# A change to a kernel

A Trainium2 kernel in raw Bass. Each change is traced through the code before it is run; then its result is given, and at the end why.

## The inputs

From the reference program:

~~~python
D_MODEL = 1024
BATCH = 1
SEQ = 256
DEPTH = 1
GRID_W = 64
CTX_LEN = 256
D_MIX = D_MODEL
D_FOURIER = D_MIX // 4
FOURIER_GROUPS = 4
D_FG = D_FOURIER // FOURIER_GROUPS
HEAD_DIM = 64
NA_HEADS = (D_MIX // 2) // HEAD_DIM
D_NA = NA_HEADS * HEAD_DIM
D_CONV = D_MIX - D_FOURIER - D_NA
CONV_WIDTH = 3
D_IN_PROJ = D_FOURIER + 3 * D_NA + 3 * D_CONV
NA_KH = 8
NA_KW = 16
NA_QB = 16
NA_KB = 32
N_GROUPS = 4
EXPERTS_PER_GROUP = 8
N_EXPERTS = N_GROUPS * EXPERTS_PER_GROUP
TOP_K = 2
D_EXPERT = 512
EPS = 1e-6
NEG_INF = -1e30
DEPTH_2 = 4
N_HEADS = D_MODEL // HEAD_DIM
SWA_KV_HEADS = max(1, N_HEADS // 8)
N_MIXERS = 3
SB_BLOCK = 128
MOBA_BLOCK = 256
MOBA_TOPK = 3
MOBA_QCHUNK = 16
SWA_WINDOW = 128
ROPE_THETA = 10000.0
D_FF = -(-8 * D_MODEL // (3 * 256)) * 256
_drawn_inputs = setup_inputs
def setup_inputs(seed=0):
    out = dict(first_inputs(seed))
    for name, value in second_inputs(seed + 1).items():
        if name != "x":
            out[name + "_2"] = value
    return out
def setup_inputs(seed=0):
    import zlib
    import numpy as np
    out = dict(_drawn_inputs(seed))
    spreads = {}
    factors = {'norm2': 2.68,
     'rpb': 8.0,
     'b_rg': 8.0,
     'b_re': 5.396,
     'norm_gain_2': 4.065,
     'moba_qk_gain_2': 8.0,
     'swa_qk_gain_2': 8.0,
     'swa_sinks_2': 200.0}
    for name, (base, spread) in spreads.items():
        noise = np.random.default_rng([zlib.crc32(name.encode()), seed]).standard_normal(out[name].shape)
        drawn = base * np.exp(spread * noise) if base else spread * noise
        out[name] = __import__('jax').numpy.asarray(drawn.astype(out[name].dtype))
    for name, factor in factors.items():
        out[name] = (out[name] * factor).astype(out[name].dtype)
    return out
~~~

## The kernel

This version passes the check below. Parts that the changes do not touch are left out, as marked.

~~~python
from contextlib import ExitStack
import numpy as np
import concourse.bass as bass
from concourse import mybir
F32 = mybir.dt.float32
F32R = mybir.dt.float32r
ALU = mybir.AluOpType
ACT = mybir.ActivationFunctionType
AX = mybir.AxisListType
P = 128
D = 1024
KT = D // P
T = 256
TT = T // P
HD = 64
# ... lines 16 to 30 left out
RING = 3
SLOT = 4096
# ... lines 33 to 63 left out
FIRST = {}
_at = 0
for _name, _n, _ in PHASES:
    FIRST[_name] = _at
    _at += _n
def build(nc, ins, out):
    layers = range(LAYERS)
    ctx = ExitStack()
    with ctx:
        offset = {}
# ... lines 74 to 85 left out
        xT = sb("xT", [P, KT, T])
        xsq = sb("xsq", [P, KT, T])
        xn = sb("xn", [P, KT, T])
        hT = sb("hT", [P, KT, T])
        rinv = sb("rinv", [P, T])
        mixT = sb("mixT", [P, KT, T])
        work = sb("work", [P, 3, 4 * 2 * T])
# ... lines 93 to 115 left out
        bank = [ctx.enter_context(nc.psum_tensor(f"bank{i}", [P, 512], F32)) for i in range(8)]
        def cst(name, lo=0, n=None):
            a, b = CONST[name]
            return const[:, a + lo:(a + lo + n) if n else b]
# ... lines 120 to 160 left out
        full = split_views(ring, xsq, xn, hT, mixT, work, qk, qn, qr, vv)
        part = split_views([as_parts(f"ring{s}", [P, SLOT]) for s in range(RING)],
# ... lines 163 to 172 left out
        part["xsq"], part["hT"], part["hid"] = tiles_at("xsq", KT), tiles_at("hT", KT), tiles_at("work", FT)
        part["hid_hi"] = [tiles_at(n, 2) for n in ("qk", "qn", "qr")] + [tiles_at(n, KT)[:, 2 * c:2 * c + 2, :] for n in ("xn", "hT") for c in range(4)]
        mix_hi, mix_lo = tiles_at("work", KT, 2 * KT * T), tiles_at("mixT", KT)
# ... lines 176 to 180 left out
        second_gu_hi = [nc.alloc_sbuf_tensor_at(f"second_gu_hi{f}", [P, KT, P], F32R, offset=offset["work"] + 4 * (2 * KT * T + f * KT * P))[:, :, :]
                        for f in range(2)]
        gained_hi, gained_lo = tiles_at("work", KT), tiles_at("work", KT, KT * T)
# ... lines 184 to 199 left out
        ctxT = ada_ring[1][:, KT * T:2 * KT * T].rearrange("p (k t) -> p k t", k=KT)
# ... lines 201 to 203 left out
        used = [sem(f"used{s}") for s in range(RING)]
# ... lines 205 to 215 left out
        sq_ready, ssq_done, ln_ms, rinv_ready, xn_ready, h_ready = (
            sem(n) for n in ("sq_ready", "ssq_done", "ln_ms", "rinv_ready", "xn_ready", "h_ready"))
        y_done, x_done = sem("y_done"), sem("x_done")
        pool_made, row_made, half_copied = (sem(n) for n in ("pool_made", "row_made", "half_copied"))
        mix_pe, mix_dve, dft_act = (sem(n) for n in ("mix_pe", "mix_dve", "dft_act"))
        na = {n: sem("na_" + n) for n in (
            "qk_proj", "qk_ready", "v_ready", "scores", "s_ready", "step", "m_ready", "e_ready", "p_ready",
            "t_done", "pt_act", "o_done", "q_landed", "k_landed", "q_used", "row_ready", "row_done", "vt_ready", "ada_ready")}
# ... lines 224 to 240 left out
        w_hi, w_lo, h_hi, h_lo, f_hi, f_lo, tile_done = (
            sem(n) for n in ("w_hi", "w_lo", "h_hi", "h_lo", "f_hi", "f_lo", "tile_done"))
# ... lines 243 to 247 left out
        def split_count(i, step, down=False):
            return (GU + KT) * i + (GU if down else 0) + step
        def wait_chunk(eng, n, r=0):
            eng.wait_ge(landed[n % RING], 16 * (n // RING + 1) + 16 * r)
        def wait_used(eng, n, r=0):
            eng.wait_ge(used[n % RING], n // RING + 1 + r)
# ... lines 254 to 271 left out
        def gu_hi(step, f):
            if step == 0:
                return first_gu_hi[f] if f < 2 else w_out_hi[f - 2]
            return second_gu_hi[f] if step == 1 and f < 2 else part["whi"][f]
        def down_hi(step, f):
# ... lines 277 to 283 stand in the diff
            with eng.If(fits == 1):
                packed()
                if rest:
# ... lines 287 to 340 left out
        def ada_buffer(m):
            return flat(work)[:, 4 * 2 * T:] if m == SPARE else ada_ring[ada_slot(ada_place(m))][:, :]
# ... lines 343 to 368 left out
                wait_used(eng, piece_chunk(layer, p))
            else:
                eng.wait_ge(piece_used, PIECES * 3 // 4 * split_before(layer) + p // 4 * 3 + p % 4 + 1)
# ... lines 372 to 377 stand in the diff
        ctx_tiles = nc.alloc_sbuf_tensor_at("ctx_parts", [P, 2, KT, T], F32R, offset=offset["ada_ring1"])
        x_parts, ctx_parts = (part["xsq"], part["hT"]), (ctx_tiles[:, 1, :, :], ctx_tiles[:, 0, :, :])
        vt = gact[0][:, :, :].rearrange("p a n -> p (a n)")
        def tiles_in(name, n):
            return nc.alloc_sbuf_tensor_at(name + "_tiles", [P, n, T], F32R, offset=offset[name])[:, :, :]
# ... lines 383 to 386 left out
        x_hi, x_lo = (t.rearrange("p k t -> p (k t)") for t in x_parts)
        out_hi = [[w_pair_hi[0].rearrange("p k n -> p (k n)"), w_pair_hi[1].rearrange("p k n -> p (k n)"),
                   w_pair_hi[2].rearrange("p k n -> p (k n)"), x_hi[:, 0:KT * P]],
                  [nc.alloc_sbuf_tensor_at("out_hi4", [P, KT * P], F32R, offset=offset["qk"])[:, :], x_lo[:, 0:KT * P],
                   nc.alloc_sbuf_tensor_at("out_hi5", [P, KT * P], F32R, offset=offset["gact1"])[:, :], x_lo[:, KT * P:2 * KT * P]]]
        @block.sync
        def _(sp):
            sp.dma_start(vec[:, :], ins["vec"]).then_inc(loaded, 16)
            const_first, const_rest = const[:, 0:N_FIRST], const[:, N_FIRST:]
            between = [((const_first, ins["const"][:, 0:N_FIRST], const_loaded), (xT[:, :, :], ins["xT"], const_loaded)),
                       (),
                       ((ada_ring[2][:, :], ins["ada_last"], head_loaded),)]
            behind = [(ctxT, ins["ctxT"], ctx_loaded), (const_rest, ins["const"][:, N_FIRST:], rest_loaded), (wf[:, :, :], ins["wf"], side_loaded),
                      (bias, ins["bias"], bias_loaded), (wr[:, :, :], ins["wr"], side_loaded)]
            for name, count, width in PHASES:
# ... lines 402 to 406 left out
                if name == "ada_head":
                    for step in range(count):
                        load(step, 0)
                        for dst, src, landed_in in between[step]:
                            sp.dma_start(dst, src).then_inc(landed_in, 16)
# ... lines 412 to 418 left out
                elif name == "na":
                    for j in range(NA_PAIRS):
                        def pair_weights(x, landed_in):
                            if x == 2 or j == 0:
                                wait_used(sp, n0 + 3 * j - RING)
                            else:
                                sp.wait_ge(na["qk_proj"] if x else na["q_used"], j)
# ... lines 426 to 435 left out
                elif name == "out_0":
# ... lines 437 to 439 left out
                    sp.wait_ge(na["q_used"], NA_PAIRS)
                    piece(0, na["q_landed"])
                    piece(3, na["q_landed"])
                    sp.wait_ge(na["qk_proj"], NA_PAIRS)
# ... lines 444 to 454 left out
                if name == "mix":
                    for dst, src, landed_in in behind:
                        sp.dma_start(dst, src).then_inc(landed_in, 16)
            sp.wait_ge(x_done, KT * (2 + 2 * LAYERS) - 1)
            sp.dma_start(out[:, 0:KT - 1, :], xT[:, 0:KT - 1, :]).then_inc(stored, 16)
            sp.wait_ge(x_done, KT * (2 + 2 * LAYERS))
            sp.dma_start(out[:, KT - 1:KT, :], xT[:, KT - 1:KT, :]).then_inc(stored, 16)
            sp.wait_ge(stored, 32)
        @block.gpsimd
        def _(pool):
# ... lines 465 to 482 left out
            pool.wait_ge(mix_pe, 3)
# ... lines 484 to 508 left out
                    for m in range(12 * (i + 1) + 1, 12 * (i + 2)):
                        chunk(m)
# ... lines 511 to 521 stand in the diff
                pe.wait_ge(sq_added, (KT - 2) * (e - 4))
                mm(b[:, 0:T], cst("ones"), xsq[:, 0, :], start=True, stop=False)
                idle_products(between, bank[0][:, T:2 * T])
                pe.wait_ge(sq_ready, tiles_before(e) + KT)
                mm(b[:, 0:T], cst("ones"), xsq[:, KT - 1, :], start=False, stop=True).then_inc(ssq_done, 1)
                idle_products(behind, bank[0][:, T:2 * T])
            def idle_products(n, dst):
                for _ in range(n):
                    mm(dst, cst("ones"), const[:, 0:T], start=True, stop=True)
            def norm_twice():
                pe.wait_ge(pool_made, 2)
                for k in range(KT):
                    pe.wait_ge(sq_ready, KT * 3 + k + 1)
                    a = mm(bank[3][:, 0:T], cst("ones"), xsq[:, k, :], start=k == 0, stop=k == KT - 1)
                    b = mm(bank[2][:, 0:T], norm_sq[:, k, :], xsq[:, k, :], start=k == 0, stop=k == KT - 1)
                a.then_inc(ssq_done, 1)
                b.then_inc(ssq_done, 1)
            def project(dst, w, lo, h, ready=None):
                for k in range(KT):
                    if ready is not None:
                        pe.wait_ge(h_ready, ready + k + 1)
                    m = mm(dst, w[:, k, lo:lo + P], h[:, k, :], start=k == 0, stop=k == KT - 1)
                return m
            def rows(dst, w, lo, n, h, t0=0, t1=TT, ready=None):
                for t in range(t0, t1):
                    for k in range(KT):
                        if ready is not None and t == t0:
                            pe.wait_ge(h_ready, ready + k + 1)
                        m = mm(dst[:, t, :], h[:, k, t * P:(t + 1) * P], w[:, k, lo:lo + n], start=k == 0, stop=k == KT - 1)
                return m
            def split_product(dst, w, x, start, stop, shared=False):
                for a, b in ((0, 0), (0, 1), (1, 0)):
                    m = mm(dst, w[a], x[b], start=start and (a, b) == (0, 0), stop=stop and a == 1, skip_group_check=shared)
                return m
            def wide_product(dst, w, x, start, stop):
# ... lines 557 to 562 left out
            def chunk3(n, cols):
                return slot(n)[:, 0:KT * cols].rearrange("p (k n) -> p k n", k=KT)
# ... lines 565 to 575 left out
            def out_low(i, f, k0, k1):
# ... lines 577 to 580 left out
                if k1 == KT:
                    m.then_inc(y_done if f < 3 else used[n % RING], 1)
            def out_proj(i):
# ... lines 584 to 593 left out
                for f in range(4):
# ... lines 595 to 598 left out
                    m.then_inc(y_done if f < 3 else used[n % RING], 1)
# ... lines 600 to 603 left out
            def mix_out(d, k0, k1):
# ... lines 605 to 608 left out
                for step in range(k0, k1):
# ... lines 610 to 612 left out
                    if step == 0:
                        pe.wait_ge(h_lo, 2 * KT + 5)
                    elif step == KT - 1:
                        pe.wait_ge(h_lo, 2 * KT + 6)
# ... lines 617 to 636 left out
            def ada(n, dst, r=0):
                wait_chunk(pe, n, r)
                four_tiles(dst, c_wide, chunk3(n, 512)).then_inc(used[n % RING], 1)
# ... lines 640 to 644 left out
            def sum_rows(m, dst):
                pe.wait_ge(ada_sum, sums_before(m) + KT)
                for q in range(4):
                    r = mm(dst[32 * q:32 * q + 32, :], cst("ones", 0, 32), ada_buffer(m)[:, q * T:(q + 1) * T], start=True, stop=True)
# ... lines 649 to 662 left out
            norm(0)
# ... lines 664 to 671 left out
            for c in range(2):
                m = mm(bank[6 + c][:, :], cst("ones"), c_spread[:, 512 * c:512 * (c + 1)], start=True, stop=True)
            m.then_inc(na["row_done"], 1)
            n = FIRST["mix"]
            wait_chunk(pe, n)
            rows(bank[0][:, :].rearrange("p (t n) -> p t n", t=TT), chunk3(n, 512), 0, T, hT, ready=0).then_inc(mix_pe, 1)
# ... lines 678 to 692 stand in the diff
            for c in range(2):
                for t in range(TT):
                    m = mm(bank[4 + c][:, :], f3[:, t, c * P:(c + 1) * P], cst("dft", t * 2 * T, 2 * T), start=t == 0, stop=t == TT - 1)
            m.then_inc(mix_pe, 1)
            n0 = FIRST["na"]
            def pair_project(dst, x, j, tokens, ready=None):
                pe.wait_ge(attn_lo, 3 * j + x + 1)
                lo = w_pair_lo[x].rearrange("p (k n) -> p k n", k=KT)
                for k in range(KT):
                    if ready is not None:
# ... lines 703 to 716 stand in the diff
                for k in range(2):
                    m = mm(bank[4 + f][:, 0:T], wf[:, k, f * P:(f + 1) * P], prob[:, k, 0:T], start=k == 0, stop=k == 1)
            m.then_inc(mix_pe, 1)
            pe.wait_ge(mix_dve, 1)
            def na_pair(j, first, last):
                if not first and not last:
                    pair_project(bank[0][:, 0:T], 0, j, x_parts).then_inc(na["q_used"], 1)
                    pair_project(bank[0][:, T:2 * T], 1, j, x_parts)
                    pair_project(bank[2][:, 0:T], 1, j, ctx_parts).then_inc(na["qk_proj"], 1)
                if not last:
                    if not first:
                        pe.wait_ge(na["v_ready"], j)
                    pair_project(bank[1][:, 0:T], 2, j, x_parts)
# ... lines 730 to 741 left out
                if not last:
                    pair_project(bank[1][:, T:2 * T], 2, j, ctx_parts).then_inc(used[n0 % RING], 1)
# ... lines 744 to 775 left out
            for d in range(KT):
# ... lines 777 to 779 left out
                elif d % 4 == 3:
                    m.then_inc(used[(FIRST["out_0"] + d // 4) % RING], 1)
            norm(2)
            group_rows(0, "norm2", 0, 1)
            for k in range(KT):
                pe.wait_ge(h_ready, KT * 2 + k + 1)
# ... lines 786 to 799 left out
            mm(bank[0][:, 2 * E:3 * E], cst("ones"), sel[:, 1, :], start=False, stop=True, skip_group_check=True).then_inc(ranked, 1)
# ... lines 801 to 867 left out
            def expert(e, h, p):
                pe.wait_ge(comb_sel, e + 1)
                mm(bank[3][:, 0:T], cst("ones")[0:E, :], comb_e[:, 0:T], start=True, stop=True).then_inc(comb_bc, 1)
                w_gu = [expert_chunk(c, h, p).rearrange("p (k n) -> p k n", k=4) for c in range(2)]
# ... lines 872 to 899 left out
            def rest():
                idle_products(5, bank[0][:, T:2 * T])
                norm_twice()
                for i in layers:
# ... lines 904 to 911 left out
                    def sb_values(c):
                        for kk in range(4):
# ... lines 914 to 917 left out
                            for k in range(2):
                                at = 2 * kk + k
                                if c == 0:
                                    pe.wait_ge(h_hi, split_norms(i, False) + at + 1)
# ... lines 922 to 925 left out
                                if c == 0:
                                    pe.wait_ge(h_lo, split_norms(i, False) + at + 1)
                                for t in range(TT):
                                    m = mm(bank[(1, 4)[c] + t][:, :], part["hT"][:, at, t * P:(t + 1) * P], hi[:, k, :], start=False, stop=at == KT - 1)
                            m.then_inc(piece_used if kk < 3 else used[piece_chunk(i, p) % RING], 1)
                    def sb_queries(j):
                        for f in range(2):
# ... lines 933 to 939 left out
                            m.then_inc(piece_used if p % 4 < 3 else used[piece_chunk(i, p) % RING], 1)
# ... lines 941 to 997 left out
                    def moba_project(g, x, f, k0=0, k1=KT):
# ... lines 999 to 1010 left out
                        if k1 == KT:
                            m.then_inc(piece_used if p % 4 < 3 else used[piece_chunk(i, p) % RING], 1)
# ... lines 1013 to 1078 left out
                    def swa_keys():
# ... lines 1080 to 1083 left out
                        project(bank[0][:, T:2 * T], w, P, hT).then_inc(sw["k_proj"], 1)
                        rows(bank[1][:, 0:T].rearrange("p (t n) -> p t n", t=TT), w, 2 * P, P, hT).then_inc(used[n % RING], 1)
                        pe.wait_ge(sw["squared"], 1)
                        mm(bank[2][:, :], cst("headones"), xsq[:, 0:2, :], start=True, stop=True).then_inc(sf["ssum"], 1)
                    def swa_query(j, k0, k1):
# ... lines 1089 to 1094 left out
                        if k1 == KT:
                            m.then_inc(used[n % RING] if j % 4 == 3 else sf["qk_proj"], 1)
                    def swa_square_sum(j):
                        pe.wait_ge(sw["squared"], j + 2)
                        mm(bank[2][:, 0:T], cst("headones"), xsq[:, 0, :], start=True, stop=True).then_inc(sf["ssum"], 1)
# ... lines 1100 to 1166 left out
                    out_proj(i)
                    n0 = FIRST[f"gu_{i}"]
                    def gate_up(step):
# ... lines 1170 to 1179 stand in the diff
                    def first_w(f, k):
                        return gu_hi(0, f)[:, k, :], part["w_gu"](n0, f)[:, k, :]
                    def shift_product():
                        for k in range(KT):
                            for half in range(2):
# ... lines 1185 to 1191 stand in the diff
                            if k == KT - 1:
                                shift_product()
                            pe.wait_ge(h_lo, split_norms(i, True) + k + 1)
# ... lines 1195 to 1201 stand in the diff
                                m = wide_product(bank[f], first_w(f, k), (part["xsq"][:, k, :], part["hT"][:, k, :]), k == 0, k == KT - 1)
                                if k == KT - 1:
                                    m.then_inc(tile_done if f < 3 else used[n0 % RING], 1)
# ... lines 1205 to 1209 left out
                    def down(step, r):
# ... lines 1211 to 1214 left out
                        for f in range(4):
                            def operands(k):
                                at = (k - parts[f]) * P
                                return (down_hi(step, f)[:, at:at + P], part["w_down"](n, f)[:, at:at + P],
                                        (part["hid_hi"][k // 2][:, k % 2, :], part["hid"][:, k, :]))
                            if step < KT - 1:
                                pe.wait_ge(w_hi, down_split(i, step, f) + 4 * RING * r)
# ... lines 1222 to 1226 left out
                            pe.wait_ge(w_lo, down_split(i, step, f) + 4 * RING * r)
                            for k in range(parts[f], parts[f + 1]):
# ... lines 1229 to 1231 left out
                                else:
                                    m = split_product(b[:, 0:T], (hi, lo), x, k == 0, k == FT - 1)
                            m.then_inc(tile_done if f < 3 else used[n % RING], 1)
# ... lines 1235 to 1238 left out
        def _(act):
            A = nc.scalar.activation
            def copy(o, i):
                return nc.scalar.copy(o, i)
# ... lines 1243 to 1246 left out
            def norm(e, src, ready, out_t, g, shift, between=None, high=None, early=None, middle=None, mods=2):
                for k in range(KT):
                    if k == KT - 2 and early:
                        early()
                    if ready:
                        act.wait_ge(ready[0], ready[1] + (k + 1) * ready[2])
                    A(xsq[:, k, :], src[:, k, :], ACT.Square).then_inc(sq_ready, 1)
                if between:
                    between()
                act.wait_ge(ssq_done, e + 1)
                A(lnms, norm_bank(e)[:, 0:T], ACT.Ln, scale=1.0 / D, bias=cst("eps")).then_inc(ln_ms, 1)
                act.wait_ge(ln_ms, e + 1)
                A(rinv[:, :], lnms, ACT.Exp, scale=-0.5).then_inc(rinv_ready, 1)
                act.wait_ge(mods_ready, mods)
                for k in range(KT):
                    act.wait_ge(xn_ready, tiles_before(e) + k + 1)
                    if k == 2 and middle:
                        middle()
                    if high is not None:
                        A(part["xsq"][:, k, :], xn[:, k, :], ACT.Identity, bias=shift(k)).then_inc(h_hi, 1)
                    else:
                        A(out_t[:, k, :], xn[:, k, :], ACT.Identity, scale=g(k), bias=shift(k)).then_inc(h_ready, 1)
# ... lines 1269 to 1277 left out
                    m = copy(row_out(c), four_of(group_bank(place, c)))
                m.then_inc(ada_taken, 1)
            def gcol(i):
# ... lines 1281 to 1289 stand in the diff
                act.wait_ge(ln_ms, e + 1)
                A(rinv2[e], qn[:, T:2 * T], ACT.Exp, scale=-0.5).then_inc(rinv_ready, 1)
            def modulated(e, dst, g, shift):
                for k in range(KT):
# ... lines 1294 to 1305 stand in the diff
            modulated(1, hcT, gcol(1), scol(modc, 0))
            def cast_pair(j, x):
                if x < 2:
# ... lines 1309 to 1312 left out
            def cast_out(c, p):
# ... lines 1314 to 1316 left out
                    wait_chunk(act, FIRST["out_0"])
                elif p == 1:
                    act.wait_ge(na["k_landed"], 16 * (NA_PAIRS + 1))
# ... lines 1320 to 1327 stand in the diff
                act.wait_ge(h_ready, KT + k + 1)
                copy(ctx_parts[0][:, k, :], hcT[:, k, :]).then_inc(h_hi, 1)
            for x in range(2):
                cast_pair(0, x)
            act.wait_ge(mix_pe, 3)
# ... lines 1333 to 1335 left out
            act.wait_ge(mix_pe, 4)
            copy(prob[:, 0, 0:T], bank[6][:, 0:T])
            copy(prob[:, 1, 0:T], bank[7][:, 0:T]).then_inc(dft_act, 1)
            act.wait_ge(mix_pe, 5)
            copy(mixT[:, 0, :], bank[4][:, 0:T])
            copy(mixT[:, 1, :], bank[5][:, 0:T]).then_inc(dft_act, 1)
            def na_pair(j, first, last):
# ... lines 1343 to 1349 left out
                if j == 2:
                    copy(first_hi, mixT[:, 0:2, :]).then_inc(h_hi, 1)
                    act.wait_ge(mix_dve, 1)
                    copy(conv_hi, mixT[:, 6:8, :]).then_inc(h_hi, 1)
# ... lines 1354 to 1368 left out
                if not last:
                    act.wait_ge(na["qk_proj"], j + 1)
# ... lines 1371 to 1393 left out
                if not first:
# ... lines 1395 to 1397 left out
                    copy(mixed_hi[1 + j], bank[3][:, 0:T]).then_inc(h_hi, 1)
# ... lines 1399 to 1445 left out
            def cast_piece(i, p):
# ... lines 1447 to 1450 left out
                copy(piece_hi[p % 3], full["w_piece"](piece_chunk(i, p), p % 4)).then_inc(attn_hi, 1)
            for k in range(KT):
# ... lines 1453 to 1455 left out
                A(xsq[:, k, :], xT[:, k, :], ACT.Square).then_inc(sq_ready, 1)
# ... lines 1457 to 1465 left out
            for k in range(KT):
                act.wait_ge(xn_ready, KT * 3 + k + 1)
                A(part["xsq"][:, k, :], xn[:, k, :], ACT.Identity, bias=mod[:, k:k + 1]).then_inc(h_hi, 1)
            for i in layers:
# ... lines 1470 to 1477 left out
                def cast_out(c, f):
# ... lines 1479 to 1481 left out
                    copy(w_out_hi[f], full["w_gu"](n, f)).then_inc(attn_hi, 1)
# ... lines 1483 to 1531 left out
                def moba_square(g, x):
                    wait_piece_used(act, i, V_PIECES + 4 * g + 2 * x + 1)
                    A(four_sq, bank[x][:, :], ACT.Square).then_inc(sf["squared"], 1)
# ... lines 1535 to 1600 left out
                def swa_raw(j):
# ... lines 1602 to 1606 left out
                    A(xsq[:, 0, :], bank[j % 2][:, 0:T], ACT.Square).then_inc(sw["squared"], 1)
# ... lines 1608 to 1615 left out
                def swa():
                    act.wait_ge(sw["k_proj"], 1)
                    copy(k_raw, bank[0][:, :])
                    A(xsq[:, 0:2, :], pair_of(bank[0]), ACT.Square).then_inc(sw["squared"], 1)
# ... lines 1620 to 1648 left out
                def split(step, r, f, down=False):
# ... lines 1650 to 1653 left out
                    elif down and step == 1 and f == 0:
                        act.wait_ge(tile_done, 3 * split_count(i, GU))
# ... lines 1656 to 1659 left out
                    elif f < 3:
                        act.wait_ge(tile_done, 3 * split_count(i, step - 1, down) + f + 1 + 3 * RING * r)
                    else:
                        wait_used(act, n - 1, r)
                    if not down and step == 2 and f < 2:
                        act.wait_ge(h_lo, split_norms(i, True) + 2 * KT)
                    copy(down_hi(step, f) if down else gu_hi(step, f), (full["w_down"] if down else full["w_gu"])(n, f)).then_inc(w_hi, 1)
                def half(step, f):
                    if f < 3:
                        act.wait_ge(tile_done, 3 * split_count(i, step) + f + 1)
# ... lines 1670 to 1694 left out
                def square(k):
                    act.wait_ge(x_done, KT * (2 + 2 * i) + k + 1)
                    A(xsq[:, k, :], xT[:, k, :], ACT.Square).then_inc(sq_ready, 1)
                def gained(k):
                    A(gained_hi[:, k, :], xT[:, k, :], ACT.Identity, scale=gain[:, 2, k:k + 1]).then_inc(h_hi, 1)
# ... lines 1700 to 1726 left out
                for k in range(KT):
                    act.wait_ge(xn_ready, tiles_before(5 + 2 * i) + k + 1)
                    A(part["xsq"][:, k, :], xn[:, k, :], ACT.Identity, bias=shift2[:, k:k + 1]).then_inc(h_hi, 1)
# ... lines 1730 to 1736 left out
                def hidden(p):
                    act.wait_ge(ffn_hid, GU * i + p + 1)
                    copy(part["hid_hi"][p], hid[:, 2 * p:2 * p + 2, :]).then_inc(f_hi, 1)
# ... lines 1740 to 1765 left out
        def _(dve):
# ... lines 1767 to 1773 left out
            def normalise(e):
                dve.wait_ge(rinv_ready, e + 1)
                for k in range(KT):
                    V.tensor_tensor(xn[:, k, :], xT[:, k, :], rinv[:, :], ALU.mult).then_inc(xn_ready, 1)
# ... lines 1778 to 1783 left out
            def split_tiles(before, mod, shift, scaled, middle=None):
                for k in range(3):
                    scaled(k).then_inc(xn_ready, 1)
                for k in range(KT):
                    dve.wait_ge(h_hi, before + k + 1)
                    V.scalar_tensor_tensor(part["hT"][:, k, :], xn[:, k, :], mod[:, shift + k:shift + k + 1], part["xsq"][:, k, :].bitcast(F32),
                                           ALU.add, ALU.subtract).then_inc(h_lo, 1)
# ... lines 1791 to 1795 left out
            def update(c, f, n, a, g):
# ... lines 1797 to 1802 left out
                if c == 0:
                    V.scalar_tensor_tensor(xT[:, d, :], bank[(4 + d) % 8][:, T:2 * T], mod[:, g * KT + d:g * KT + d + 1], xT[:, d, :],
                                           ALU.mult, ALU.add).then_inc(half_added, 1)
                    dve.wait_ge(half_added, (4 + KT - 1) * (a - 1) + d + 1)
                V.scalar_tensor_tensor(xT[:, d, :], bank[(4 + d) % 8][:, 0:T], mod[:, g * KT + d:g * KT + d + 1], xT[:, d, :],
                                       ALU.mult, ALU.add).then_inc(x_done, 1)
            def add_squares(e, k0, k1):
                for k in range(k0, k1):
                    dve.wait_ge(sq_ready, tiles_before(e) + k + 1)
                    if k > 1:
                        dve.wait_ge(sq_added, (KT - 2) * (e - 5) + k - 1)
                    V.tensor_tensor(xsq[:, 0, :], xsq[:, 0, :], xsq[:, k, :], ALU.add).then_inc(sq_added, 1)
            def normalise_in(e, src):
                dve.wait_ge(rinv_ready, e + 1)
                for k in range(KT):
                    if e == 1:
                        dve.wait_ge(h_ready, k + 1)
                    V.tensor_tensor(xn[:, k, :], src[:, k, :], rinv2[e], ALU.mult).then_inc(xn_ready, 1)
# ... lines 1821 to 1824 left out
            for n in range(N_HEAD):
                if n == 2:
                    normalise_in(0, xT)
# ... lines 1828 to 1835 left out
            then(V.tensor_tensor(modc[:, :], m2[:, :, 1], vc("b_ada", 0, 2 * KT), ALU.add), "mods")
            V.scalar_tensor_tensor(gain[:, 0, :], mod[:, KT:2 * KT], 1.0, vc("norm1"), ALU.add, ALU.mult)
            V.scalar_tensor_tensor(gain[:, 1, :], modc[:, KT:2 * KT], 1.0, vc("norm1"), ALU.add, ALU.mult).then_inc(mods_ready, 1)
# ... lines 1839 to 1844 stand in the diff
                V.tensor_tensor(w_pair_lo[x], w_pair[x], w_pair_hi[x].rearrange("p k n -> p (k n)").bitcast(F32), ALU.subtract).then_inc(attn_lo, 1)
            for k in range(KT):
# ... lines 1847 to 1857 stand in the diff
            for f in range(2):
                tap = [vc("w_conv", 3 * f + t, 1) for t in range(3)]
                then(V.tensor_scalar(cv[:, f, :], ch[:, f, :], tap[1], None, ALU.mult), "mods")
                then(V.scalar_tensor_tensor(cv[:, f, 1:T], ch[:, f, 0:T - 1], tap[0], cv[:, f, 1:T], ALU.mult, ALU.add), "mods")
                then(V.scalar_tensor_tensor(cv[:, f, 0:T - 1], ch[:, f, 1:T], tap[2], cv[:, f, 0:T - 1], ALU.mult, ALU.add), "mods")
            V.tensor_tensor(mixT[:, 6:8, :], cv[:, :, :], bank[1][:, :].rearrange("p (t n) -> p t n", t=2), ALU.mult).then_inc(mix_dve, 1)
            def low_out(c, step):
                p = OUT_PIECES[step]
                dve.wait_ge(attn_hi, 3 * NA_PAIRS + 4 * c + step + 1)
                V.tensor_tensor(part["w_piece"](FIRST["out_0"] + c, p), full["w_piece"](FIRST["out_0"] + c, p), out_hi[c][p].bitcast(F32),
                                ALU.subtract).then_inc(attn_lo, 1)
            def low_mixed(j):
                if j == 2:
                    for k, hi, done in ((0, first_hi, 2), (6, conv_hi, 3)):
                        dve.wait_ge(h_hi, 2 * KT + done)
                        V.tensor_tensor(mix_lo[:, k:k + 2, :], mixT[:, k:k + 2, :], hi.bitcast(F32), ALU.subtract).then_inc(h_lo, 1)
                dve.wait_ge(h_hi, 2 * KT + j + (2 if j > 1 else 0))
                V.tensor_tensor(mix_lo[:, 1 + j, :], bank[3][:, 0:T], mixed_hi[1 + j].bitcast(F32), ALU.subtract).then_inc(h_lo, 1)
# ... lines 1876 to 1878 left out
            def ada_dots(j, q0, q1):
                for q in range(q0, q1):
# ... lines 1881 to 1885 left out
                    if q % 4 == 3:
                        m.then_inc(used[n % RING], 1)
# ... lines 1888 to 1895 left out
                    V.tensor_reduce(stat[:, 0, :], soft[:, :, :], AX.X, ALU.max).then_inc(na["step"], 1)
# ... lines 1897 to 2009 left out
            V.tensor_tensor(R(0, G), lg, B(S(0), G), ALU.subtract).then_inc(hot_ready, 1)
# ... lines 2011 to 2018 left out
            V.tensor_tensor(S(7), S(6), S(4), ALU.subtract).then_inc(top_ready, 1)
# ... lines 2020 to 2108 left out
            for i in layers:
# ... lines 2110 to 2114 left out
                def low_out(c, f):
                    n = FIRST[f"out_{i + 1}"] + c
                    dve.wait_ge(attn_hi, out_splits(i) + 4 * c + f + 1)
                    V.tensor_tensor(part["w_gu"](n, f), full["w_gu"](n, f), w_out_hi[f][:, :, :].bitcast(F32),
                                    ALU.subtract).then_inc(attn_lo, 1)
                def low_mix(k, j, at):
                    dve.wait_ge(k["o_ready"], j)
                    V.tensor_tensor(mix_lo[:, at, :], bank[3][:, 0:T], mix_hi[:, at, :].bitcast(F32), ALU.subtract).then_inc(o_low, 1)
# ... lines 2123 to 2126 left out
                def sb():
# ... lines 2128 to 2138 left out
                    for j in range(PAIRS + 1):
# ... lines 2140 to 2160 left out
                        if j >= 1:
                            dve.wait_ge(sk["sp_high"], base + j)
                            V.tensor_tensor(sp_lo, soft_l[:, 2:4, :], sp_hi.bitcast(F32), ALU.subtract).then_inc(sk["sp_low"], 1)
# ... lines 2164 to 2264 left out
                def swa_maxima(j):
# ... lines 2266 to 2276 left out
                    V.tensor_tensor(stat[:, 4, :], vc("sinks", 4 * j, 4), stat[:, 0, :], ALU.subtract).then_inc(sf["sink_in"], 1)
# ... lines 2278 to 2332 left out
                def gained_low(k):
                    dve.wait_ge(h_hi, split_norms(i, True) + k + 1)
                    V.scalar_tensor_tensor(gained_lo[:, k, :], xT[:, k, :], gain[:, 2, k:k + 1], gained_hi[:, k, :].bitcast(F32),
                                           ALU.mult, ALU.subtract).then_inc(h_lo, 1)
                def split(step, r, f, down=False):
                    n = FIRST[f"down_{i}" if down else f"gu_{i}"] + step
                    if down:
# ... lines 2340 to 2346 stand in the diff
                    dve.wait_ge(half_copied, halves_copied(i, step, f))
                    V.tensor_tensor(gu_sums(step, f), bank[f][:, 0:T], gu_sums(step, f), ALU.add).then_inc(gu_sum, 1)
                def product(step):
# ... lines 2350 to 2361 left out
                def scale_gate():
                    dve.wait_ge(tile_done, 3 * split_count(i, 0) + 1)
# ... lines 2364 to 2373 left out
                dve.wait_ge(h_hi, split_norms(i, True) + 1)
                V.tensor_tensor(shift_parts[:, :, 1], mods(i)[:, 3 * KT:4 * KT], shift_parts[:, :, 0].bitcast(F32), ALU.subtract)
# ... lines 2376 to 2399 left out
                def hidden(p):
                    dve.wait_ge(f_hi, GU * i + p + 1)
                    two = slice(2 * p, 2 * p + 2)
                    V.tensor_tensor(part["hid"][:, two, :], hid[:, two, :], part["hid_hi"][p].bitcast(F32), ALU.subtract).then_inc(f_lo, 1)
# ... lines 2404 to 2446 left out
def constants():
# ... lines 2448 to 2479 left out
    norm = 1.0 / np.sqrt(T * HD)
# ... lines 2481 to 2567 left out
~~~

## The check

Each version is built for the chip and then run in the instruction-level simulator with its race detector on. The run must end, and the outputs must be finite and agree with the reference within bounds. A version can fail by a data race, a semaphore race, a deadlock, NaN or inf, wrong values, a read of memory that it has not written, or a refusal by the build. The simulator fills memory that was never written with NaN and refuses most reads of bytes that still belong to an earlier tile.

## Change 1, to the kernel above

~~~diff
--- before.py
+++ after.py
@@ -277,7 +277,7 @@
             return first_down_hi if (step, f) == (0, 0) else part["whd"][f]
         DOWN_ORDER = (0, 2, 3, 1)
         def down_split(i, step, f):
-            return 4 * split_count(i, step, True) + (DOWN_ORDER.index(f) if step == 0 else f) + 1
+            return MIX_SPLITS + 4 * split_count(i, step, True) + (DOWN_ORDER.index(f) if step == 0 else f) + 1
         def moe_branches(eng, expert, packed, before=None, last=None, rest=None):
             eng.wait_ge(win_ready, 1)
             fits = eng.value_load(win[0:1, 0:1], min_val=0, max_val=1)
@@ -372,6 +372,9 @@
         def epoch(layer):
             kind = KINDS[layer] == "sb"
             return PAIRS * sum((KINDS[i] == "sb") == kind for i in range(layer))
+        mix_w_hi = [nc.alloc_sbuf_tensor_at(f"mix_w_hi{f}", [P, KT, P], F32R, offset=offset["work"] + 4 * f * KT * P)[:, :, :] for f in range(4)]
+        ctx_sq = mixT
+        MIX_SPLITS = 4
         w_pair = [full["w_piece"](FIRST["na"], x) for x in range(3)]
         w_pair_lo = [part["w_piece"](FIRST["na"], x) for x in range(3)]
         w_pair_hi = [part["whi"][0], part["whi"][1], w_out_hi[0]]
@@ -511,11 +514,11 @@
         @block.tensor
         def _(pe):
             mm = nc.tensor.matmul
-            def norm(e):
+            def norm(e, sq=xsq):
                 b = norm_bank(e)
                 for k in range(KT):
                     pe.wait_ge(sq_ready, tiles_before(e) + k + 1)
-                    m = mm(b[:, 0:T], cst("ones"), xsq[:, k, :], start=k == 0, stop=k == KT - 1)
+                    m = mm(b[:, 0:T], cst("ones"), sq[:, k, :], start=k == 0, stop=k == KT - 1)
                 m.then_inc(ssq_done, 1)
             def norm_of_sums(e, between=0, behind=0):
                 b = norm_bank(e)
@@ -678,15 +681,21 @@
             project(bank[1][:, 0:T], chunk3(n, 512), 256, hT)
             project(bank[1][:, T:2 * T], chunk3(n, 512), 384, hT).then_inc(used[n % RING], 1)
             pe.wait_ge(ln_ms, 1)
-            norm(1)
+            norm(1, ctx_sq)
             n += 1
-            wait_chunk(pe, n)
+            def mix_product(dst, f):
+                pe.wait_ge(w_lo, f + 1)
+                for k in range(KT):
+                    if f == 0:
+                        pe.wait_ge(h_lo, k + 1)
+                    m = split_product(dst, (mix_w_hi[f][:, k, :], part["w_gu"](n, f)[:, k, :]), (x_parts[0][:, k, :], x_parts[1][:, k, :]), k == 0, k == KT - 1)
+                return m
             pe.wait_ge(mods_ready, 1)
-            project(bank[2][:, 0:T], chunk3(n, 512), 0, hT)
-            project(bank[2][:, T:2 * T], chunk3(n, 512), 128, hT).then_inc(mix_pe, 1)
+            mix_product(bank[2][:, 0:T], 0)
+            mix_product(bank[2][:, T:2 * T], 1).then_inc(mix_pe, 1)
             pe.wait_ge(rinv_ready, 2)
-            project(bank[3][:, 0:T], chunk3(n, 512), 256, hT)
-            project(bank[3][:, T:2 * T], chunk3(n, 512), 384, hT).then_inc(used[n % RING], 1)
+            mix_product(bank[3][:, 0:T], 2)
+            mix_product(bank[3][:, T:2 * T], 3).then_inc(used[n % RING], 1)
             pe.wait_ge(dft_act, 1)
             pe.wait_ge(rest_loaded, 16)
             f3 = qr[:, :].rearrange("p (t n) -> p t n", t=TT)
@@ -703,14 +712,14 @@
                         pe.wait_ge(h_lo, ready + k + 1)
                     m = split_product(dst, (w_pair_hi[x][:, k, :], lo[:, k, :]), tuple(t[:, k, :] for t in tokens), k == 0, k == KT - 1)
                 return m
-            pair_project(bank[0][:, 0:T], 0, 0, x_parts, KT).then_inc(na["q_used"], 1)
+            pair_project(bank[0][:, 0:T], 0, 0, x_parts).then_inc(na["q_used"], 1)
             pair_project(bank[0][:, T:2 * T], 1, 0, x_parts)
             pe.wait_ge(dft_act, 3)
             for c in range(2):
                 mm(bank[6 + c][:, 0:T], cst("cd"), soft[:, c, 0:T], start=True, stop=False)
                 m = mm(bank[6 + c][:, 0:T], cst("sd"), soft[:, c, T:2 * T], start=False, stop=True)
             m.then_inc(mix_pe, 1)
-            pair_project(bank[2][:, 0:T], 1, 0, ctx_parts).then_inc(na["qk_proj"], 1)
+            pair_project(bank[2][:, 0:T], 1, 0, ctx_parts, KT).then_inc(na["qk_proj"], 1)
             pe.wait_ge(dft_act, 4)
             pe.wait_ge(side_loaded, 32)
             for f in range(2):
@@ -1170,10 +1179,10 @@
                         n = n0 + step
                         for f in range(4):
                             pe.wait_ge(gu_sum, 4 * (GU * i + step - 1) + f + 1)
-                            pe.wait_ge(w_hi, 4 * split_count(i, step) + f + 1)
+                            pe.wait_ge(w_hi, MIX_SPLITS + 4 * split_count(i, step) + f + 1)
                             for k in range(KT):
                                 high_product(bank[f], gu_hi(step, f)[:, k, :], (part["xsq"][:, k, :], part["hT"][:, k, :]), k == 0)
-                            pe.wait_ge(w_lo, 4 * split_count(i, step) + f + 1)
+                            pe.wait_ge(w_lo, MIX_SPLITS + 4 * split_count(i, step) + f + 1)
                             for k in range(KT):
                                 m = low_product(bank[f], part["w_gu"](n, f)[:, k, :], (part["xsq"][:, k, :], part["hT"][:, k, :]), k == KT - 1)
                             m.then_inc(tile_done if f < 3 else used[n % RING], 1)
@@ -1185,7 +1194,7 @@
                                 mm(bank[0][:, 0:2], first_w(0, k)[half], shift_parts[:, k, :], start=(k, half) == (0, 0), stop=(k, half) == (KT - 1, 1))
                     def gained_gate():
                         pe.wait_ge(x_done, KT * (2 + 2 * i) + 5)
-                        pe.wait_ge(w_lo, 4 * split_count(i, 0) + 1)
+                        pe.wait_ge(w_lo, MIX_SPLITS + 4 * split_count(i, 0) + 1)
                         for k in range(KT):
                             if k == KT // 2 + 1:
                                 norm_of_sums(5 + 2 * i)
@@ -1195,7 +1204,7 @@
                             m = split_product(bank[5][:, 0:T], first_w(0, k), (gained_hi[:, k, :], gained_lo[:, k, :]), k == 0, k == KT - 1, True)
                         m.then_inc(tile_done, 1)
                     def first_gate_up():
-                        pe.wait_ge(w_lo, 4 * split_count(i, 0) + 4)
+                        pe.wait_ge(w_lo, MIX_SPLITS + 4 * split_count(i, 0) + 4)
                         for k in range(KT):
                             pe.wait_ge(h_lo, split_norms(i, True) + KT + k + 1)
                             for f in range(1, 4):
@@ -1281,9 +1290,9 @@
                 return lambda k: gain[:, i, k:k + 1]
             def scol(t, lo):
                 return lambda k: t[:, lo + k:lo + k + 1]
-            def squares(src):
+            def squares(src, sq):
                 for k in range(KT):
-                    A(xsq[:, k, :], src[:, k, :], ACT.Square).then_inc(sq_ready, 1)
+                    A(sq[:, k, :], src[:, k, :], ACT.Square).then_inc(sq_ready, 1)
             def inverse(e):
                 act.wait_ge(ssq_done, e + 1)
                 A(qn[:, T:2 * T], bank[3][:, 0:T], ACT.Ln, scale=1.0 / D, bias=cst("eps")).then_inc(ln_ms, 1)
@@ -1294,12 +1303,18 @@
                     act.wait_ge(xn_ready, KT * e + k + 1)
                     A(dst[:, k, :], xn[:, k, :], ACT.Identity, scale=g(k), bias=shift(k)).then_inc(h_ready, 1)
             act.wait_ge(const_loaded, 32)
-            squares(xT)
+            squares(xT, xsq)
             inverse(0)
             act.wait_ge(mods_ready, 1)
             modulated(0, hT, gcol(0), scol(mod, 0))
+            for k in range(KT):
+                copy(x_parts[0][:, k, :], hT[:, k, :]).then_inc(h_hi, 1)
+            n = FIRST["mix"] + 1
+            wait_chunk(act, n)
+            for f in range(4):
+                copy(mix_w_hi[f], full["w_gu"](n, f)).then_inc(w_hi, 1)
             act.wait_ge(ctx_loaded, 16)
-            squares(ctxT)
+            squares(ctxT, ctx_sq)
             act.wait_ge(mix_pe, 1)
             copy(qr[:, :], bank[0][:, :]).then_inc(dft_act, 1)
             inverse(1)
@@ -1320,8 +1335,6 @@
                 else:
                     act.wait_ge(na["q_landed"], 16 * (NA_PAIRS + 2))
                 copy(out_hi[c][p], full["w_piece"](FIRST["out_0"] + c, p)).then_inc(attn_hi, 1)
-            for k in range(KT):
-                copy(x_parts[0][:, k, :], hT[:, k, :]).then_inc(h_hi, 1)
             act.wait_ge(mix_pe, 2)
             copy(gact[0][:, :, :], bank[2][:, :].rearrange("p (t n) -> p t n", t=2)).then_inc(dft_act, 1)
             for k in range(KT):
@@ -1839,6 +1852,14 @@
             dve.wait_ge(na["row_done"], 1)
             for c in range(2):
                 V.tensor_copy(c_row[:, 512 * c:512 * (c + 1)], bank[6 + c][:, :])
+            n = FIRST["mix"] + 1
+            for f in range(4):
+                dve.wait_ge(w_hi, f + 1)
+                V.tensor_tensor(part["w_gu"](n, f), full["w_gu"](n, f), mix_w_hi[f].bitcast(F32), ALU.subtract).then_inc(w_lo, 1)
+            wait_used(dve, FIRST["mix"])
+            for k in range(KT):
+                dve.wait_ge(h_hi, k + 1)
+                V.tensor_tensor(x_parts[1][:, k, :], hT[:, k, :], x_parts[0][:, k, :].bitcast(F32), ALU.subtract).then_inc(h_lo, 1)
             normalise_in(1, ctxT)
             def low_pair(j, x):
                 dve.wait_ge(attn_hi, 3 * j + x + 1)
@@ -1847,11 +1868,8 @@
                 dve.wait_ge(h_hi, KT + k + 1)
                 V.tensor_tensor(ctx_parts[1][:, k, :], hcT[:, k, :], ctx_parts[0][:, k, :].bitcast(F32), ALU.subtract).then_inc(h_lo, 1)
             low_pair(0, 0)
-            n = FIRST["mix"] + 1
-            wait_used(dve, n)
-            for k in range(KT):
-                V.tensor_tensor(x_parts[1][:, k, :], hT[:, k, :], x_parts[0][:, k, :].bitcast(F32), ALU.subtract).then_inc(h_lo, 1)
             low_pair(0, 1)
+            wait_used(dve, FIRST["mix"] + 1)
             dve.wait_ge(dft_act, 2)
             ch, cv = gact[1], gact[2]
             then(V.tensor_tensor(ch[:, :, :], gact[0][:, :, :], bank[3][:, :].rearrange("p (t n) -> p t n", t=2), ALU.mult), "mods")
@@ -2340,7 +2358,7 @@
                         dve.wait_ge(w_hi, down_split(i, step, f) + 4 * RING * r)
                         m = V.tensor_tensor(part["w_down"](n, f), full["w_down"](n, f), down_hi(step, f).bitcast(F32), ALU.subtract)
                     else:
-                        dve.wait_ge(w_hi, 4 * split_count(i, step) + f + 1 + 4 * RING * r)
+                        dve.wait_ge(w_hi, MIX_SPLITS + 4 * split_count(i, step) + f + 1 + 4 * RING * r)
                         m = V.tensor_tensor(part["w_gu"](n, f), full["w_gu"](n, f), gu_hi(step, f).bitcast(F32), ALU.subtract)
                     m.then_inc(w_lo, 1)
                 def add_half(step, f):
~~~

### Trace

1. The hunks, in order.
- `down_split` gains `MIX_SPLITS` (`w_hi`, `w_lo` targets).
- New names: `mix_w_hi[0..3]` (F32R, in `work`), `ctx_sq = mixT`, `MIX_SPLITS = 4`.
- PE `norm` takes its squares buffer as an argument.
- PE: `norm(1)` reads `mixT`; four `project` calls on chunk `FIRST["mix"] + 1` become `mix_product` into banks 2 and 3, waiting on `w_lo` and `h_lo`.
- PE `pair_project`: the `h_lo` wait with base `KT` moves from `x_parts` to `ctx_parts`.
- PE `gate_up`, `gained_gate`, `first_gate_up`: `w_hi`/`w_lo` targets plus 4.
- ACT `squares` takes a destination.
- ACT: the copies `hT` to `x_parts[0]` move up behind `modulated(0, ...)`; four new casts increment `w_hi`; context squares go to `mixT`.
- ACT: the old copy loop is removed.
- DVE: four weight subtracts (`w_lo`), `wait_used(dve, FIRST["mix"])`, eight `x_parts[1]` subtracts waiting on `h_hi`, all ahead of `normalise_in(1, ctxT)`.
- DVE: the old low loop is removed; `wait_used(dve, FIRST["mix"] + 1)` moves behind `low_pair(0, 1)`.
- DVE `split`: `w_hi` target plus 4.

2. Counts on `w_hi` and `w_lo`. Each gets four early increments. For i = 0, step 0, f = 0 DVE `split` waits for 4 + 0 + 1 = 5, the first FFN cast; f = 3 gives 8. `gained_gate` waits for `w_lo` 5, `first_gate_up` for 8, and `down_split(0, 0, 0)` is 4 + 4·GU + 1. `MIX_SPLITS` is bound later in `build` than the definition of `down_split` but before the engine blocks call it. Every printed wait is shifted; any others stand in omitted lines.

3. Counts on `h_hi` and `h_lo`. ACT still gives `h_hi` 1..8 for `x_parts[0]` and 9..16 for `ctx_parts[0]`, matching `dve.wait_ge(h_hi, KT + k + 1)`. On `h_lo` the order flips: `x_parts[1]` gives 1..8, `ctx_parts[1]` 9..16. `mix_product` waits for 1..8 at f = 0, and `pair_project(..., ctx_parts, KT)` for 9..16. Totals stay 16, so `2 * KT + 5` keeps its meaning.

4. Is there a wait cycle? PE: `norm(1)` needs `sq_ready` 9..16, from ACT squares that now stand behind `wait_chunk(act, n)`. That load can depend only on earlier `used` counts; its wait is omitted. DVE needs `w_hi` 1..4 (ACT, early), `used` of the first mix chunk (PE, ahead of `norm(1)`), `h_hi` 1..8. `inverse(1)` needs only `norm(1)` and `mix_pe` 1. `normalise_in(1)` then follows and feeds `modulated(1)`. No printed wait points backwards, so no deadlock appears.

5. The moved copy and its neighbour on ACT. `modulated` runs `A(dst[:, k, :], xn[:, k, :], ...).then_inc(h_ready, 1)` for k = 0..7, writing `hT` and raising `h_ready` to 8. Directly after it stands `copy(x_parts[0][:, k, :], hT[:, k, :])`. Trip k = 0 reads `hT[:, 0, :]`, written eight instructions earlier; k = 4 reads tile 4; k = 7 reads tile 7. Does ACT wait on `h_ready` between write and read? The loop has no wait, and the last wait inside `modulated` is `act.wait_ge(xn_ready, 8)`, a DVE count that says nothing of ACT's own writes of `hT`.

6. What ordered this read before? At the old place the copies stood behind `act.wait_ge(mix_pe, 1)`. `mix_pe` 1 is attached to the last matmul of `rows(..., hT, ready=0)`, which waits `pe.wait_ge(h_ready, ready + k + 1)` for k = 0..7. So every `hT` write had completed, known through PE. The move puts the copies ahead of that wait, and nothing replaces it. The sibling loop for the context shows the intended form: `act.wait_ge(h_ready, KT + k + 1)` before `copy(ctx_parts[0][:, k, :], hcT[:, k, :])`.

7. Does queue order close it? The Trainium skill, in "PSUM — Partial Sum Buffer", calls the ScalarE queue strict FIFO, which fixes issue order only. The Trainium skill, in "VectorE: DVE Perf Modes", reports stale reads for same-engine read-after-write without a semaphore, a ScalarE case among them, and says the compiler treats such a pair as needing a semaphore. It also notes that one intervening DVE op removed the staleness on the chip, and here seven instructions intervene; that is a measurement on VectorE, not an ordering between these two accesses. The write and the read of `hT[:, k, :]` have no semaphore between them on any schedule: a data race.

8. The write side of the same copy. `x_parts[0]` is `part["xsq"]`, over `xsq`, which `norm(0)` read on PE. `inverse(0)` has `act.wait_ge(ssq_done, 1)`, attached to the last matmul of `norm(0)`, which also waited for all eight squares. Closed by that line. The context squares no longer overwrite `xsq`, so the high parts survive.

9. `x_parts[1]` is `part["hT"]`, written over `hT` in place. Readers of full `hT`: `rows` and two `project` calls on PE, ended by `used` of chunk `FIRST["mix"]` (matmuls complete in program order), covered by `wait_used(dve, FIRST["mix"])`; the ACT copy of tile k, covered by `h_hi` k + 1. The second chunk no longer reads full `hT`. Both readers are ordered.

10. `mix_w_hi`. Each tile is 8·128·4 = 4096 bytes, so four cover bytes 0..16384 of `work`, of 3·2048·4 = 24576. The spare ada buffer starts at element 2048, byte 8192, and so overlaps f = 2 and 3; when it is first written is omitted. ACT writes each tile before DVE (`w_hi` f + 1) and PE (`w_lo` f + 1) read it. The lines defining `soft`, `prob`, `hcT` and `c_spread`, and ACT's copies behind `mix_pe` 3, are left out, so their overlap with this range is not judged.

11. Ring slot. DVE rewrites slice f in place after the ACT cast read it (`w_hi` f + 1), which itself followed `wait_chunk(act, n)`. That replaces the removed `wait_chunk(pe, n)`, since PE waits `w_lo`. `used[n % RING]` still comes from PE's last matmul.

12. `mixT` as squares. ACT writes all eight tiles, PE reads after `sq_ready` 9..16. Later writers: ACT behind `mix_pe` 5, DVE behind `wait_used(dve, FIRST["mix"] + 1)`, both after `norm(1)` in PE order. The same wait guards DVE's reads of bank 3; bank 1 is covered by the earlier `wait_used`.

13. PSUM and operands. Bank 2 takes group f = 0 in columns 0..255, closed before f = 1 starts in 256..511; `start` is set once per group. Bank 3 is written behind `rinv_ready` 2, after the Ln read it. Operands are F32R on both sides, output fp32 of 256 columns, and the DVE subtracts are SBUF only, all starting at partition 0.

14. Weighing. Counts, banks and in-place writes close on printed waits. The one open place is the ACT read of `hT` in the moved copy, which lost its ordering through `mix_pe` 1 and has no `h_ready` wait. It is unordered on every schedule and comes at the first added instruction, ahead of any possible overlap in `work`. The forecast is a data race on `hT`.

Verdict before the run: it fails with a data race (chance of passing: 14 in 100).

### Result

The version failed with a data race.

~~~text
RaceCondition: Single-core race (core 0)
READ(hT) without proper synchronization with prior op WRITE(hT) which is Activation instruction #13, but this READ is only synchronized with Activation instructions through #12.
Prior Instruction I-20590 : ACT Activation wait:S[xn_ready]>=1 out=[dt.float32@hT_set:[[2048, 128], [1, 256]]] in=[dt.float32@xn_set:[[2048, 128], [1, 256]], dt.float32@mod_set:[[48, 128], [1, 1]], dt.float32@gain_set:[[24, 128], [1, 1]], 0] func=ActivationFunctionType.Identity  update:S[h_ready]++1
Current Instruction I-20605 : ACT TensorCopy out=[dt.float32r@acts_65_set:[[18296, 128], [1, 256]]] in=[dt.float32@hT_set:[[2048, 128], [1, 256]]]  update:S[h_hi]++1
~~~

## Trying a fix

Steps 5 to 7 found this fault. The WRITE, Activation instruction #13, is `modulated(0, ...)` at k = 0 (`xn_ready` >= 1, `h_ready` up); the READ, covered only through #12, is the moved TensorCopy of `hT` that increments `h_hi`. Each tile needs its `h_ready` count.

~~~diff
--- before.py
+++ after.py
@@ -1309,4 +1309,5 @@
             modulated(0, hT, gcol(0), scol(mod, 0))
             for k in range(KT):
+                act.wait_ge(h_ready, k + 1)
                 copy(x_parts[0][:, k, :], hT[:, k, :]).then_inc(h_hi, 1)
             n = FIRST["mix"] + 1
~~~

The wait for `h_ready` k + 1 puts each copy behind the completed write of its tile. All eight increments stand earlier on ACT, so it adds no wait cycle, and it moves no count. The main risk is a second fault hidden by the first: `mix_w_hi` covers bytes of `work` whose other users stand in left-out lines, and the layout that `w_gu` gives the mix chunk is not printed. Passing is somewhat more likely than not. Chance of passing: 66 in 100.

The patched version passed the check.

The run confirms the cause and, for these inputs, shows no second fault; the patched version was not run on a chip. The patch cures the fault: copy k waits for exactly the write it reads. It gives up no part of the change, and the copies stay ahead of the `mix_pe` wait. The printed lines show no other place to mend. The forecast's doubts about `work` and the `w_gu` layout rested on left-out lines.

## Why change 1 failed

The rule comes from the message: queue order does not order a read after a write on one engine; a wait that covers the writer's completion does. Before the change `act.wait_ge(mix_pe, 1)` gave that cover through PE.

Harm on a chip is not settled: the skill page that step 7 cites measured stale reads between consecutive instructions, while here seven ScalarE instructions lie between each write and its read.

The trace in hindsight. The forecast before the run was right, by the real cause; steps 5 to 7 decided it.

Step 4 is false in "`inverse(1)` needs only `norm(1)` and `mix_pe` 1": it also waits for `ln_ms` 2, raised by its own Ln, and stands behind `ctx_loaded` 16. No cycle follows from either.

Steps 2, 4 and 10 rested partly on left-out lines. The patched version keeps `mix_w_hi` over bytes 0 to 16384 of `work` and the shifted counts, and it passed, so the simulator found no race in that range and no deadlock.

To carry over. When an instruction is moved earlier on its engine, list the waits it now stands ahead of and check whether one of them, even through another engine, was what ordered its read after its own engine's write; if so, and no wait still ahead of it covers that write's completion, it needs a wait that does, for example one on the writer's semaphore, or an explicit drain.
